# A change to a kernel

A Trainium2 kernel in raw Bass. Each change is traced through the code before it is run; then its result is given, and at the end why.

## The inputs

From the reference program:

~~~python
D_MODEL = 1024
BATCH = 1
SEQ = 512
DEPTH = 1
HEAD_DIM = 64
GROUP_WIDTH = D_MODEL // 4
MIX_WIDTH = 4 * GROUP_WIDTH
N_GROUP_HEADS = GROUP_WIDTH // HEAD_DIM
SHORT_CONV_K = 3
DSWA_CONFIGS = ((128, 1), (512, 4), (2048, 16))
POOL_WINDOWS = (2, 4, 8, 16)
POOL_GROUP = GROUP_WIDTH // len(POOL_WINDOWS)
ROPE_THETA = 500000.0
ROPE_DIM = HEAD_DIM // 4
Q_BLOCK = 128
MEM_LEN = 256
XA_HEADS = 4
XA_HEAD_DIM = D_MODEL // XA_HEADS
D_FF = ((8 * D_MODEL // 3 + 127) // 128) * 128
FFN_CONV_K = 3
RMS_EPS = 1e-6
NEG_INF = -1e30
FORGET_BIAS_INIT = 3.0
N_IN = 3 * GROUP_WIDTH + 3 * GROUP_WIDTH + 3 * GROUP_WIDTH + N_GROUP_HEADS + GROUP_WIDTH
DEPTH_2 = 2
N_A = DEPTH_2 // 2
N_B = DEPTH_2 - N_A
CHUNK = 128
D_GATE = D_MODEL
N_GROUPS = 8
GROUP_DIM = D_GATE // N_GROUPS
N_HEADS = 8
V_DIM = 2 * HEAD_DIM
QK_WIDTH = N_HEADS * 2 * HEAD_DIM
V_WIDTH = N_HEADS * V_DIM
D_FF_2 = int(math.ceil(8 * D_MODEL / 3 / 256) * 256)
EPS = 1e-6
_drawn_inputs = setup_inputs
def setup_inputs(seed=0):
    out = dict(first_inputs(seed))
    for name, value in second_inputs(seed + 1).items():
        if name != "x":
            out[name + "_2"] = value
    return out
def setup_inputs(seed=0):
    import zlib
    import numpy as np
    out = dict(_drawn_inputs(seed))
    spreads = {}
    factors = {'b_forget': 64.0,
     'pool_scale': 5.366,
     'g_xa': 8.0,
     'g_mem': 8.0,
     'g_ffn': 3.279,
     'b_norm_2': 3.349,
     'b_lambda_2': 5.808,
     'b_subln_2': 3.457}
    for name, (base, spread) in spreads.items():
        noise = np.random.default_rng([zlib.crc32(name.encode()), seed]).standard_normal(out[name].shape)
        drawn = base * np.exp(spread * noise) if base else spread * noise
        out[name] = __import__('jax').numpy.asarray(drawn.astype(out[name].dtype))
    for name, factor in factors.items():
        out[name] = (out[name] * factor).astype(out[name].dtype)
    return out
~~~

## The kernel

This version passes the check below. Parts that the changes do not touch are left out, as marked.

~~~python
import math
from contextlib import ExitStack
import numpy as np
import concourse.bass as bass
from concourse import mybir
F32 = mybir.dt.float32
F32R = mybir.dt.float32r
I32 = mybir.dt.int32
ALU = mybir.AluOpType
ACT = mybir.ActivationFunctionType
AX = mybir.AxisListType
P = 128
D = 1024
S = 512
KC = D // P
M = 256
MB = M // P
TB = S // P
HD = 64
FF = 2816
FC = FF // P
G = D // 4
GC = G // P
N_FORGET = G // HD
XA_HEADS = 4
XC = D // XA_HEADS // P
N_DIFF = 8
# ... lines 28 to 32 left out
ROPE_DIM = HD // 4
# ... lines 34 to 51 left out
FIRST = {}
N_UNITS = 0
for _name, _n in UNITS:
    FIRST[_name] = N_UNITS
# ... lines 56 to 72 left out
CAT = {}
N_CONSTS = 0
for _name, _n in CONSTS:
    CAT[_name] = N_CONSTS
# ... lines 77 to 84 left out
def bass_two_blocks(nc, weights, x_cols, mem_cols, positions, params, consts, dil_table, head_rows, alibi_table, head_picks,
# ... lines 86 to 89 left out
    def stage(name, *signals):
        return {s: sem(f"{name}_{s}") for s in signals}
# ... lines 92 to 100 left out
    with ctx:
        def sb(name, shape, dt=F32, where=ctx):
            return where.enter_context(nc.sbuf_tensor(name, shape, dt))
        x = sb("x", [P, KC, S])
        xg_hi = sb("xg_hi", [P, KC, S], F32R)
        xg_lo = sb("xg_lo", [P, KC, S], F32R)
# ... lines 107 to 117 left out
        con = sb("con", [P, N_CONSTS])
        sb("r_to_line", [P, LINE // 2])
        r_cols = sb("r_cols", [P, S])
        squares = sb("squares", [P, 2, S])
        square_sum = sb("square_sum", [P, S])
        lam_in = sb("lam_in", [P, 4 * HD])
        s_ctx = ExitStack()
        mix = dict(hi=sb("mix_hi", [P, KC, S], F32R, s_ctx), lo=sb("mix_lo", [P, KC, S], F32R, s_ctx))
        kv_ctx = ExitStack()
        xa = dict(hi=mix["hi"], lo=mix["lo"], k=sb("xa_k", [P, KC, M], F32, kv_ctx), v=sb("xa_v", [P, MB, D], F32, kv_ctx))
        kv_ctx.close()
        rope = dict(
# ... lines 130 to 136 stand in the diff
            dil=sb("dil", [P, BAND], F32, m_ctx),
            c_rows=sb("c_rows", [P, S], F32, m_ctx), nci=sb("nci", [P, TB, N_FORGET], F32, m_ctx))
        memory = dict(
            sq=sb("mem_sq", [P, 2, M], F32, m_ctx), acc=sb("mem_acc", [P, M], F32, m_ctx),
            diagonal=sb("mem_diagonal", [P, M], F32, m_ctx), rms_rows=sb("mem_rms_rows", [P, MB], F32, m_ctx),
            r_cols=sb("mem_r_cols", [P, M], F32, m_ctx), r_rows=sb("mem_r_rows", [P, MB], F32, m_ctx))
        m_top = ExitStack()
        rope.update(
# ... lines 145 to 167 left out
        for set_ in range(2):
            for part in ("qhi", "qlo", "khi", "klo"):
                at1[f"{part}{set_}"] = sb(f"at1_{part}{set_}", [P, S], F32R, m_ctx)
            at1[f"vhi{set_}"] = xg_hi[:, 6 + set_, :]
            at1[f"vlo{set_}"] = xg_lo[:, 6 + set_, :]
        m_ctx.close()
        def turned_probs(t):
            if t // 2 % 2 == 0:
                return xg_hi[:, 4 + t % 2, :], xg_lo[:, 4 + t % 2, :]
            if t // 8 < 2 * GC - 1:
                return mix["hi"][:, KC - 2 + t % 2, :], mix["lo"][:, KC - 2 + t % 2, :]
# ... lines 179 to 184 stand in the diff
            return (square_sum[:] if c < 6 else mix["proj"][:, 0, :])[:, c % 2 * M:(c % 2 + 1) * M]
        c_ctx = ExitStack()
        xa.update(q=sb("xa_q", [P, KC, S], F32, c_ctx))
        at2 = attention_buffers("at2", c_ctx, XC * S, XC * M, MB * XC * P, 3, M, MB * S)
        c_ctx.close()
        s_ctx.close()
        f_ctx = ExitStack()
        ffn = dict(
# ... lines 193 to 195 left out
            gate=sb("gate", [P, S], F32, f_ctx), h=sb("hid", [P, S], F32, f_ctx))
# ... lines 197 to 245 left out
        ps = ctx.enter_context(nc.psum_tensor("ps", [P, 8, S], F32))
        ident = con[:, CAT["ident"]:CAT["ident"] + P]
        ones = con[:, CAT["ones"]:CAT["ones"] + P]
# ... lines 249 to 251 left out
        loads = stage("loaded", "input", "second", "rest", "con", "early", "tables", "later")
        N_EARLY, N_TABLES, N_MEM, N_SPATIAL_TABLES = 2, 3, 5, 2
# ... lines 254 to 258 left out
        used = sem("units_used")
        x_ready = sem("x_ready")
        xg_hi_ready = sem("xg_hi_ready")
        xg_ready = sem("xg_ready")
        sq_ready = sem("squares_ready")
# ... lines 264 to 270 left out
        w_in = stage("w_in", "evacuated", "v_ready")
        gate = stage("gate", "steps", "abs_exp", "c", "turned", "rows")
        rot = stage("rope", "steps", "trig", "swapped", "prod", "prod_cos", "done")
# ... lines 274 to 287 left out
        GATED = {"gu0": 0, "gu1": FC}
# ... lines 289 to 293 left out
        EARLY = tuple(name for name, _ in UNITS if name.endswith("_early"))
# ... lines 295 to 297 left out
        finals = stage("final", "pairs", "r_rows", "diagonal", "spread", "scaled", "stored", "copied", "late")
        NORM = {"mix": 0, "xa": 1, "ffn": 2, "first": 3, "a": 4, "ffn0": 5, "kv": 6, "ffn1": 7, "final": 8}
        SPLIT = {"mix": 0, "xa": 1, "ffn": 2, "first": 3, "ffn0": 4, "kv": 5, "ffn1": 6}
        POOL_RESULTS = (0, 1)
        HALF = (slice(0, S // 2), slice(S // 2, S))
        final = dict(squares=result, diagonal=square_sum[:], gained=squares, copy=r_cols[:])
        FINAL_BANKS = [(6 + b) % 8 for b in range(TB)]
# ... lines 305 to 312 stand in the diff
        @block.sync
        def _(sp):
            sp.dma_start(par[:], params).then_inc(loads["input"], 16)
            sp.dma_start(x[:, 0:2, :], x_cols[:, 0:2, :]).then_inc(loads["input"], 16)
            sp.dma_start(w_raw[:, 0, :], weights[0]).then_inc(w_loaded[0], 16)
            sp.dma_start(x[:, 2:KC // 2, :], x_cols[:, 2:KC // 2, :]).then_inc(loads["second"], 16)
            sp.dma_start(x[:, KC // 2:, :], x_cols[:, KC // 2:, :]).then_inc(loads["rest"], 16)
            sp.dma_start(w_raw[:, 1, :], weights[1]).then_inc(w_loaded[1], 16)
            def rows(u):
# ... lines 322 to 343 left out
            def row_pairs(u0):
                for f in range(LAST):
                    u, k, half = u0 + f, 2 * (f // 2), slice(S * (f % 2), S * (f % 2 + 1))
# ... lines 347 to 350 left out
            done = 2
            for name, n in UNITS:
                if name in RESIDUALS or name in EARLY:
# ... lines 354 to 358 left out
                    done = FIRST[name] + n
            rows_of(done, N_UNITS)
            for c in range(len(POOL_RESULTS), KC):
                sp.wait_ge(finals["scaled"], c + 1 - len(POOL_RESULTS))
                sp.dma_start(out[:, c, :], result[:, c, :]).then_inc(finals["stored"], 16)
            sp.wait_ge(finals["stored"], 16 * KC)
        @block.tensor
        def _(pe):
# ... lines 367 to 480 left out
            def input_sums():
                pe.wait_ge(loads["con"], 16)
# ... lines 483 to 487 left out
            pe.wait_ge(w_in["evacuated"], 2)
            for p in range(OPENING, OPENING + 2):
                panel(u0 + p, None, ps[:, p % 2, :], xg_hi, xg_lo)
            with pe.Fori(0, 4) as i:
                for s in range(2):
                    p = OPENING + 2 + s
                    pe.wait_ge(w_in["evacuated"], at(p - 1, i, 2))
# ... lines 495 to 500 left out
            for p in (15, 16):
                pe.wait_ge(w_in["evacuated"], p - 1)
# ... lines 503 to 512 left out
            for u in range(u0 + 17, u0 + 21):
                values(u0 + 17, u, xg_hi, xg_lo, TB, (4, 5, 6, 7), 2)
                if u == u0 + 18:
                    pe.wait_ge(loads["tables"], 16 * N_TABLES)
                    pe.wait_ge(w_in["evacuated"], 17)
# ... lines 518 to 521 left out
            pe.wait_ge(gate["c"], 1)
            for b in range(TB):
                mm = nc.tensor.matmul(ps[:, 2, b * N_FORGET:(b + 1) * N_FORGET], mix["c_rows"][0:N_FORGET, b * P:(b + 1) * P],
                                      ident[0:N_FORGET, 0:N_FORGET], start=True, stop=True)
            mm.then_inc(gate["turned"], 1)
            pe.wait_ge(mix_ready, 4)
            def early_unit(t):
                for j in (2 * t, 2 * t + 1):
                    if j == 1:
                        pe.wait_ge(gate["rows"], 1)
                    if j >= 4:
                        pe.wait_ge(early["added"], ADDED["w_out_early"] + j - 1)
                    early_column("w_out_early", j, MIX_EARLY_BANKS[j], mix["hi"], mix["lo"])
            early_unit(0)
            pe.wait_ge(w_in["v_ready"], TB)
            def gate_rows(h):
                if h == 2:
# ... lines 539 to 546 stand in the diff
                b = t % 8 // 2
                if t % 8 == 0:
                    pe.wait_ge(a1["staged"], t // 8 + 1)
                if t >= 2:
                    pe.wait_ge(a1["least"], t)
                w = P * (b + 1)
                qh, ql, kh, kl = group_buffers(t, ("qhi", "qlo", "khi", "klo"))
                block_ = slice(b * P, (b + 1) * P)
                for k, (q_, k_) in enumerate(((qh, kh), (qh, kl), (ql, kh))):
                    for h in range(2):
                        rows = slice(HD * h, HD * h + HD)
                        mm = nc.tensor.matmul(ps[:, h, 0:w], q_[rows, block_], k_[rows, 0:w], start=k == 0, stop=k == 2)
                        if k == 2:
                            mm.then_inc(a1["scores"], 1)
            def turn(t):
# ... lines 562 to 566 left out
                mm.then_inc(a1["turned"], 1)
# ... lines 568 to 584 left out
            def memory_half(t):
                m, half = t // 2, t % 2
                u = FIRST["mem_k"] + m
                if half == 0:
                    pe.wait_ge(w_ready, u + 1)
                    if m == 0:
                        pe.wait_ge(mem["lo"], KC)
                        pe.wait_ge(gate["rows"], 1 + N_FORGET)
                    if 2 <= m < KC:
                        pe.wait_ge(mem["k_ready"], m - 1)
                if m == KC:
                    pe.wait_ge(mem["k_ready"], KC - 1 + half)
                if m == KC + 4:
                    pe.wait_ge(mem["v_ready"], 1 + half)
# ... lines 599 to 608 left out
                if half:
                    mm.then_inc(used, 1)
# ... lines 611 to 655 left out
            def weigh(h):
# ... lines 657 to 661 left out
                for d in range(XC):
                    for j in range(MB):
                        vc = slice((j * XC + d) * P, (j * XC + d + 1) * P)
                        pc = slice(j * S, (j + 1) * S)
# ... lines 666 to 806 left out
            def head_spread(h, bank):
# ... lines 808 to 811 left out
                pick = head_picks_r[:, h % 4 * P:(h % 4 + 1) * P]
                nc.tensor.matmul(ps[:, bank, :], pick, hi, start=True, stop=False)
                nc.tensor.matmul(ps[:, bank, :], pick, lo, start=False, stop=True).then_inc(a3["spread"], 1)
            def first_columns(h):
# ... lines 816 to 820 left out
                for j in range(2):
                    wh, wl = tile(u % 2, 2 * h + j)
                    mm = product(ps[:, 3 if j else 7, :], wh, wl, da["xb_hi"][:, h, :], da["xb_lo"][:, h, :], h == 0, h == LAST - 1)
                    if h == LAST - 1:
                        mm.then_inc(used if j else early["first"], 1)
# ... lines 826 to 829 left out
            def diff_item(n):
                def scores(n):
# ... lines 832 to 839 left out
                    for k, (q_, k_) in enumerate(((qh, kh), (qh, kl), (ql, kh))):
                        for h in range(2):
                            rows = slice(HD * h, HD * h + HD)
# ... lines 843 to 846 left out
                def turn(n):
# ... lines 848 to 857 left out
                    mm.then_inc(a3["turned"], 1)
                def weigh(n):
# ... lines 860 to 866 left out
                    last = 2 * pair + 1
# ... lines 868 to 877 left out
                if n >= 12 and n % TB == 0 and n // TB - 3 < N_DIFF - 1 and n != 28:
                    head_sums(n // TB - 3)
                if n == 30:
                    pe.wait_ge(a3["normed"], 4)
                    head_sums(4)
                if n == 25:
                    heads_turned(0, 3)
                if n == 26:
                    pe.wait_ge(kv["qk"], 2 * N_DIFF)
# ... lines 887 to 892 stand in the diff
                    head_spread(3, 2)
                p = EARLY_PANELS + n // 2
                if p < 2 * N_DIFF:
                    if n % 2 == 0 and n:
                        pe.wait_ge(kv["qk"], p)
                    half_panel(qk0 + p, ps[:, 7, :], *qk_input(p), n % 2)
# ... lines 899 to 905 left out
            pe.wait_ge(a3["least"], 8 * N_DIFF)
# ... lines 907 to 916 left out
            head_spread(7, 1)
            into_residual("bo", KC, 4, da["xb_hi"], da["xb_lo"], a3["out_lo"], lambda k: k + 1,
                          {0: (a3["pt"], 4 * N_DIFF), 2: (a3["out"], N_DIFF + 1), 3: (early["added"], ADDED["bo_early"] + KC - 1),
                           4: (a3["normed"], N_DIFF), 7: (early["added"], ADDED["bo_early"] + KC)}, LAST)
            st = ffn_stages["gu"]
            hidden("gu1", "ffn1", st, 4)
# ... lines 923 to 937 stand in the diff
            for _ in range(2):
                nc.tensor.matmul(ps[:, 3, 0:P], ident, ident, start=True, stop=True)
            for bank in (2, 3):
                for b in range(TB):
                    pe.wait_ge(finals["diagonal"], b + 1)
                    mm = nc.tensor.matmul(ps[:, bank, b * P:(b + 1) * P], ones, final["diagonal"][:, b * P:(b + 1) * P],
                                          start=True, stop=True)
                mm.then_inc(finals["spread"], 1)
        @block.scalar
        def _(act):
            def split(u, i=None):
                if u >= N_UNITS:
                    return
                act.wait_ge(w_loaded[u % 2], at(16 * (u // 2 + 1), i, 16))
                if u >= 2:
                    act.wait_ge(used, at(u - 1, i, 2))
                nc.scalar.activation(w_hi[:, u % 2, :], w_raw[:, u % 2, :], ACT.Copy).then_inc(w_hi_ready, 1)
            def norm_input(norm, gain, finals_only=False, first_split=None):
                n = NORM[norm]
                for c in range(KC):
                    act.wait_ge(x_ready, KC * (n - 1) + c + 1)
                    if not finals_only:
                        nc.scalar.activation(xg_hi[:, c, :], x[:, c, :], ACT.Copy, scale=column(gain, c)).then_inc(xg_hi_ready, 1)
# ... lines 961 to 965 left out
                    if finals_only and c == KC - 1:
                        nc.scalar.activation(lam_dot[:], lam_exp[:], ACT.Sqrt)
                        for half in range(2):
                            if half:
                                act.wait_ge(x_ready, KC * n + 1)
                            nc.scalar.activation(final["squares"][:, c, HALF[half]], x[:, c, HALF[half]],
                                                 ACT.Square).then_inc(sq_ready, 1)
                        continue
                    to = final["squares"][:, c, :] if finals_only else squares[:, c % 2, :]
                    nc.scalar.activation(to, x[:, c, :], ACT.Square).then_inc(sq_ready, 1)
                    if finals_only and c in POOL_RESULTS:
                        nc.scalar.activation(final["gained"][:, POOL_RESULTS.index(c), :], x[:, c, :], ACT.Copy,
                                             scale=column("g_final", c)).then_inc(finals["copied"], 1)
# ... lines 979 to 1017 left out
            act.wait_ge(loads["input"], 2 * 16)
            u0 = FIRST["w_in"]
            for c in range(KC):
                if c == 2:
                    act.wait_ge(loads["second"], 16)
                if c == KC // 2:
                    act.wait_ge(loads["rest"], 16)
                nc.scalar.activation(xg_hi[:, c, :], x[:, c, :], ACT.Copy, scale=column("g_mix", c)).then_inc(xg_hi_ready, 1)
                if c == 0:
                    act.wait_ge(w_loaded[0], 16)
                    nc.scalar.activation(w_hi[:, 0, 0:S], w_raw[:, 0, 0:S], ACT.Copy).then_inc(first_half, 1)
                if c == 1:
                    nc.scalar.activation(w_hi[:, 0, S:], w_raw[:, 0, S:], ACT.Copy).then_inc(w_hi_ready, 1)
                if c == KC // 2:
                    act.dma_start(con[:], consts).then_inc(loads["con"], 16)
            split(u0 + 1)
            for c in range(KC):
# ... lines 1035 to 1038 left out
                nc.scalar.activation(squares[:, c % 2, :], x[:, c, :], ACT.Square).then_inc(sq_ready, 1)
# ... lines 1040 to 1045 left out
            def memory_fetch(half):
                if half:
                    act.wait_ge(mem["sq"], KC // 2)
                act.dma_start(squares[:].rearrange("p a t -> p (a t)"),
                              mem_cols[:, 4 * half:4 * half + 4, :].rearrange("p c t -> p (c t)")).then_inc(loads["later"], 16)
            def memory_squares(half):
                act.wait_ge(loads["later"], 16 * (half + 1))
# ... lines 1053 to 1060 left out
            with act.Fori(0, 3) as i:
# ... lines 1062 to 1065 left out
            act.wait_ge(w_in["evacuated"], 1)
            nc.scalar.activation(rope["g1"][0:N_FORGET, :], mix["proj"][0:N_FORGET, 0, :], ACT.Abs,
                                 bias=column("b_forget", 0, slice(0, N_FORGET))).then_inc(gate["abs_exp"], 1)
            act.wait_ge(gate["abs_exp"], 1)
            nc.scalar.activation(rope["g2"][0:N_FORGET, :], rope["g1"][0:N_FORGET, :], ACT.Exp, scale=-1.0).then_inc(gate["abs_exp"], 1)
            split(u0 + 11)
            memory_squares(1)
# ... lines 1073 to 1100 stand in the diff
                nc.scalar.activation(mix["hi"][:, c, :], mix["proj"][:, 1 + c, :], ACT.Copy).then_inc(small["hi"], 1)
            for c in range(GC):
                act.wait_ge(small["product"], c + 1)
                nc.scalar.activation(mix["hi"][:, GC + c, :], ps[:, c, :], ACT.Copy, scale=column("pool_scale", c)).then_inc(small["hi"], 1)
            split(u0 + 21)
            split(u0 + 22)
# ... lines 1107 to 1112 stand in the diff
                act.wait_ge(gate["turned"], h + 2)
                nc.scalar.activation(mix["proj"][:, 1 + h, :], ps[:, 6 + h % 2, :], ACT.Copy).then_inc(gate["rows"], 1)
            act.wait_ge(mem["sq"], KC)
            act.wait_ge(r_ready, 1)
            act.wait_ge(gate["c"], 1)
            act.dma_start(squares[:].rearrange("p a t -> p (a t)"), mem_cols[:, 0:4, :].rearrange("p c t -> p (c t)")
                          ).then_inc(loads["later"], 16)
            act.dma_start(square_sum[:], mem_cols[:, 4:6, :].rearrange("p c t -> p (c t)")).then_inc(loads["later"], 16)
            act.dma_start(mix["proj"][:, 0, :], mem_cols[:, 6:8, :].rearrange("p c t -> p (c t)")).then_inc(loads["later"], 16)
            act.wait_ge(rot["done"], 4)
            act.wait_ge(w_in["evacuated"], 17)
            act.wait_ge(w_in["v_ready"], TB)
            act.wait_ge(used, FIRST["w_in"] + 2 * KC + 5)
            def stage_part(g, name, src, scale):
                to = at1[f"{name}{g % 2}"].rearrange("p (a n) -> p a n", a=src.shape[1])
                return nc.scalar.activation(to, src, ACT.Copy, scale=scale).then_inc(a1["staged_hi"], 1)
# ... lines 1129 to 1145 left out
            def hi(t):
                act.wait_ge(a1["turned"], t + 1)
# ... lines 1148 to 1150 left out
                nc.scalar.activation(turned_probs(t)[0][:, 0:w], ps[:, 2 + t % 2, 0:w], ACT.Copy).then_inc(a1["pt_hi"], 1)
            def output(g):
                act.wait_ge(a1["pv"], 8 * (g + 1))
                for h in range(2):
                    rows = slice(HD * h, HD * h + HD)
                    nc.scalar.activation(mix["hi"][rows, 4 + g, :], ps[0:HD, 4 + h, :], ACT.Copy).then_inc(a1["out_hi"], 1)
            def memory_in(c):
                if c == 0:
                    act.wait_ge(loads["later"], N_MEM * 16)
                nc.scalar.activation(mem_split(xg_hi, c), mem_input(c), ACT.Copy, scale=column("g_mem", c)).then_inc(mem["hi"], 1)
            def memory_out(t):
                m = t // 2 - 1
                if t % 2 == 0 and 0 <= m < 2 * KC:
                    if m in (KC + 3, KC + 7):
                        h = (m - KC) // 4
                        act.wait_ge(mem["r"], 1)
                        for b in range(MB):
                            if b == 0:
                                act.wait_ge(mem["values"], h + 1)
                            else:
                                act.wait_ge(used, FIRST["mem_k"] + m + 1)
# ... lines 1172 to 1200 left out
            def stage_part(g, name, src, scale):
                to = at2[f"{name}{g % 2}"][:].rearrange("p (a n) -> p a n", a=src.shape[1])
# ... lines 1203 to 1220 left out
            def hi(t):
# ... lines 1222 to 1225 left out
                to = at2["pt_hi"][:, h % 2, :].rearrange("p (j n) -> p j n", j=MB)[:, :, b * P:(b + 1) * P]
# ... lines 1227 to 1344 left out
            def swiglu(name, norm, base):
                st, done = ffn_stages["gu"], GATED[name]
# ... lines 1347 to 1478 left out
        def _(dve):
            def split(u, i=None):
                if u >= N_UNITS:
                    return
                dve.wait_ge(w_hi_ready, at(u + 1, i, 2))
                nc.vector.tensor_tensor(w_lo[:, u % 2, :], w_raw[:, u % 2, :], w_hi[:, u % 2, :].bitcast(F32),
                                        ALU.subtract).then_inc(w_ready, 1)
# ... lines 1486 to 1503 left out
            def into_residual(name, n, norm, gain, bank0, done=0):
# ... lines 1505 to 1516 left out
                for j in range(KC):
                    if j % 2:
                        dve.wait_ge(used, u0 + n - LAST + j // 2 + 1)
                    else:
                        dve.wait_ge(proj_sums, KC // 2 * RESIDUALS.index(name) + j // 2 + 1)
                    for part in HALF if gain is None and j == KC - 1 else (slice(0, S),):
                        nc.vector.tensor_tensor(x[:, j, part], ps[:, (bank0 + j) % 8, part], x[:, j, part],
                                                ALU.add).then_inc(x_ready, 1)
# ... lines 1525 to 1531 left out
            def early_sum(name, j, bank):
                if j % 2:
                    dve.wait_ge(used, FIRST[name] + j // 2 + 1)
                else:
                    dve.wait_ge(early["first"], FIRSTS[name] + j // 2 + 1)
                nc.vector.tensor_tensor(x[:, j, :], ps[:, bank, :], x[:, j, :], ALU.add).then_inc(early["added"], 1)
            nc.vector.memset(squares[:, 0, 0:2 * P], 0.0).then_inc(idle, 1)
            for c in range(KC):
                if c == 0:
                    dve.wait_ge(loads["input"], 2 * 16)
                if c == 1:
                    dve.wait_ge(first_half, 1)
                    nc.vector.tensor_tensor(w_lo[:, 0, 0:S], w_raw[:, 0, 0:S], w_hi[:, 0, 0:S].bitcast(F32),
                                            ALU.subtract).then_inc(first_half, 1)
                if c == 2:
                    dve.wait_ge(w_hi_ready, 1)
                    nc.vector.tensor_tensor(w_lo[:, 0, S:], w_raw[:, 0, S:], w_hi[:, 0, S:].bitcast(F32),
                                            ALU.subtract).then_inc(w_ready, 1)
                    dve.wait_ge(loads["second"], 16)
                if c == KC // 2:
                    dve.wait_ge(loads["rest"], 16)
# ... lines 1553 to 1555 left out
            dve.wait_ge(loads["early"], 16 * N_EARLY)
            for h in range(2):
                a, b = (lam_in[:, (2 * h + k) * HD:(2 * h + k + 1) * HD] for k in range(2))
                nc.vector.tensor_tensor_reduce(a, a, b, 1.0, 0.0, ALU.mult, ALU.add, lam_dot[:, h:h + 1]).then_inc(lams["dots"], 1)
# ... lines 1560 to 1564 left out
            u0 = FIRST["w_in"]
            split(u0 + 5)
            def input_panel(p):
                dve.wait_ge(used, u0 + p + 1)
                scaled(mix["proj"][:, p, :], OPENING_BANKS[p] if p < OPENING else p % 2, w_in["evacuated"])
                if p >= 4:
                    split(u0 + p + 2)
            counted = [0]
            def step(ins, s):
                counted[0] += 1
                ins.then_inc(s, 1)
                dve.wait_ge(s, counted[0])
            rope_sign = con[:, CAT["rope_perm"] + P - 1:CAT["rope_perm"] + P]
# ... lines 1578 to 1586 stand in the diff
            step(nc.vector.tensor_scalar(turns, turns, -ROUNDER, None, ALU.add), rot["steps"])
            step(nc.vector.scalar_tensor_tensor(out=red, in0=turns, scalar=-TURN_1, in1=ang, op0=ALU.mult, op1=ALU.add), rot["steps"])
            input_panel(OPENING)
            for part in (TURN_2, TURN_3, TURN_4):
                step(nc.vector.scalar_tensor_tensor(out=red, in0=turns, scalar=-part, in1=red, op0=ALU.mult, op1=ALU.add), rot["steps"])
            input_panel(OPENING + 1)
            step(nc.vector.tensor_scalar(red, red, PI_BELOW, -PI_BELOW, ALU.min, ALU.max), rot["steps"])
            step(nc.vector.scalar_tensor_tensor(out=ang, in0=red, scalar=-1.0, in1=red, op0=ALU.mult, op1=ALU.max), rot["steps"])
            step(nc.vector.tensor_scalar(ang, ang, -1.0, math.pi / 2, ALU.mult, ALU.add), rot["steps"])
            for p in range(OPENING + 2, 9):
                input_panel(p)
# ... lines 1598 to 1603 stand in the diff
                if p == 0:
                    step(nc.vector.tensor_scalar(g3, g2, 2.0, None, ALU.add), gate["steps"])
                    step(nc.vector.reciprocal(g1, g3), gate["steps"])
                if p == 1:
                    step(nc.vector.tensor_tensor(g3, g2, g1, ALU.mult), gate["steps"])
                    step(nc.vector.tensor_tensor(g4, g3, g3, ALU.mult), gate["steps"])
                if p == 2:
                    step(nc.vector.tensor_scalar(g1, g4, 1.0 / 15, None, ALU.mult), gate["steps"])
                if 2 <= p < 5:
                    for k in (13 - 4 * (p - 2), 11 - 4 * (p - 2)):
                        step(nc.vector.scalar_tensor_tensor(out=g1, in0=g1, scalar=1.0 / k, in1=g4, op0=ALU.add,
                                                            op1=ALU.mult), gate["steps"])
                if p == 5:
                    step(nc.vector.scalar_tensor_tensor(out=g1, in0=g1, scalar=1.0, in1=g3, op0=ALU.add, op1=ALU.mult),
                         gate["steps"])
                    step(nc.vector.tensor_scalar(g2, mix["proj"][0:N_FORGET, 0, :], column("b_forget", 0, slice(0, N_FORGET)),
                                                 0.0, ALU.add, ALU.min), gate["steps"])
                if p == 6:
                    step(nc.vector.scalar_tensor_tensor(out=g2, in0=g1, scalar=-2.0, in1=g2, op0=ALU.mult, op1=ALU.add),
                         gate["steps"])
                    step(nc.vector.memset(g3, 1.0), gate["steps"])
                if p == 7:
                    nc.vector.tensor_tensor_scan(mix["c_rows"][0:N_FORGET, :], g3, g2, 0.0, ALU.mult, ALU.add).then_inc(gate["c"], 1)
            def rotated(c):
# ... lines 1628 to 1640 stand in the diff
                scaled(mix["proj"][:, 9 + p, :], 1 - p % 2, w_in["evacuated"])
                split(u0 + 11 + p)
                gate_steps(p)
                if p == 5:
                    dve.wait_ge(mem["rms"], 1)
                    nc.vector.reciprocal(memory["r_rows"][:], memory["rms_rows"][:]).then_inc(mem["r"], 1)
                    dve.wait_ge(mem["r"], 1)
                    for b in range(MB):
                        nc.vector.tensor_scalar(memory["diagonal"][:, b * P:(b + 1) * P], ident, memory["r_rows"][:, b:b + 1], None,
# ... lines 1650 to 1655 left out
            for c in range(GC):
                dve.wait_ge(small["hi"], c + 1)
                nc.vector.tensor_tensor(mix["lo"][:, c, :], mix["proj"][:, 1 + c, :], mix["hi"][:, c, :].bitcast(F32),
                                        ALU.subtract).then_inc(mix_ready, 1)
            for c in range(GC):
                dve.wait_ge(small["hi"], GC + c + 1)
                nc.vector.scalar_tensor_tensor(out=mix["lo"][:, GC + c, :], in0=ps[:, c, :], scalar=column("pool_scale", c),
                                               in1=mix["hi"][:, GC + c, :].bitcast(F32), op0=ALU.mult,
                                               op1=ALU.subtract).then_inc(mix_ready, 1)
            split(u0 + 21)
            dve.wait_ge(used, u0 + 21)
            for b in range(TB):
                nc.vector.tensor_scalar(mix["v"][:, b, :], ps[:, 4 + b, :], r_rows[:, b:b + 1], None,
                                        ALU.mult).then_inc(w_in["v_ready"], 1)
            split(u0 + 22)
            dve.wait_ge(rot["done"], 4)
            dve.wait_ge(w_in["v_ready"], TB)
# ... lines 1673 to 1679 left out
            def stage_qk(g):
                s, c = g % 2, g // 2
                stage_part(g, 3 * g + 1, "q", mix["proj"][:, 9 + 4 * s + c:10 + 4 * s + c, :], -HD ** -0.5)
                stage_part(g, 3 * g + 2, "k", mix["proj"][:, 11 + 4 * s + c:12 + 4 * s + c, :], None).then_inc(a1["staged"], 1)
# ... lines 1684 to 1686 left out
            def least(t):
                b = t % 8 // 2
                w = P * (b + 1)
                if t >= 3:
                    dve.wait_ge(a1["turned"], t - 2)
# ... lines 1692 to 1694 left out
                else:
                    dve.wait_ge(loads["tables"], 16 * N_TABLES)
# ... lines 1697 to 1714 left out
            def output(g):
                for h in range(2):
                    dve.wait_ge(a1["out_hi"], 2 * g + h + 1)
                    rows = slice(HD * h, HD * h + HD)
                    ins = nc.vector.tensor_tensor(mix["lo"][rows, 4 + g, :], ps[0:HD, 4 + h, :], mix["hi"][rows, 4 + g, :].bitcast(F32),
# ... lines 1720 to 1804 left out
                    nc.vector.tensor_tensor(xa["lo"][:, XC * h + d, :], ps[:, 4 + d, :], xa["hi"][:, XC * h + d, :].bitcast(F32),
                                            ALU.subtract).then_inc(a2["out"], 1)
# ... lines 1807 to 1855 left out
                nc.vector.tensor_tensor(chunk(ffn["lo"], at(done, i, 1)), ffn["h"][:],
                                        chunk(ffn["hi"], at(done, i, 1)).bitcast(F32), ALU.subtract).then_inc(st["hid"], 1)
# ... lines 1858 to 1888 left out
            for g in range(N_SPATIAL):
                wg = sg["w"][:, g * P:(g + 1) * P]
                ins = nc.vector.tensor_tensor(wg, wg, con[:, CAT["keep"]:CAT["keep"] + P], ALU.mult)
# ... lines 1892 to 1958 left out
                nc.vector.tensor_tensor(sg["lo"][:, g, :], sg["u"][:, g, :], sg["hi"][:, g, :].bitcast(F32),
                                        ALU.subtract).then_inc(a_in["ready"], 1)
# ... lines 1961 to 1994 left out
            def swiglu(name, norm, base):
                st, done = ffn_stages["gu"], GATED[name]
# ... lines 1997 to 2009 left out
                    nc.vector.tensor_tensor(chunk(ffn["lo"], at(0, i, 1)), ffn["h"][:], chunk(ffn["hi"], at(0, i, 1)).bitcast(F32),
                                            ALU.subtract).then_inc(st["hid"], 1)
# ... lines 2012 to 2121 left out
            def heads_lo(g):
                hi, lo = token_rows(g)
                dve.wait_ge(a3["rms"], 4 * g + 4)
                nc.vector.tensor_tensor(lo, ps[0:4, 3 if g == 0 else 0, :], hi.bitcast(F32), ALU.subtract).then_inc(a3["rms"], 1)
# ... lines 2126 to 2129 left out
            def head_lo(h):
# ... lines 2131 to 2135 left out
                nc.vector.tensor_tensor(da["xb_lo"][:, h, :], da["o"][:, h, :], da["xb_hi"][:, h, :].bitcast(F32),
                                        ALU.subtract).then_inc(a3["out_lo"], 1)
# ... lines 2138 to 2149 left out
            output_column(7)
            head_normed(6, 0)
            head_normed(7, 1)
            head_lo(6)
            head_lo(7)
            split(FIRST["bo"] + 1)
            dve.wait_ge(early["added"], ADDED["bo_early"] + KC)
# ... lines 2157 to 2162 stand in the diff
                dve.wait_ge(finals["r_rows"], pair + 1)
                for b in (2 * pair, 2 * pair + 1):
                    nc.vector.tensor_scalar(final["diagonal"][:, b * P:(b + 1) * P], ident, r_rows[:, b:b + 1], None,
                                            ALU.mult).then_inc(finals["diagonal"], 1)
            dve.wait_ge(finals["spread"], 1)
            for c in range(len(POOL_RESULTS), KC):
                nc.vector.scalar_tensor_tensor(out=result[:, c, :], in0=x[:, c, :], scalar=column("g_final", c), in1=ps[:, 2, :],
                                               op0=ALU.mult, op1=ALU.mult).then_inc(finals["scaled"], 1)
        @block.gpsimd
        def _(pool):
            def sum_squares(norm, sums=square_sum):
                n = NORM[norm]
                for c in range(KC):
                    k = KC * n + c
                    pool.wait_ge(sq_ready, k + 1)
                    if c == 0:
                        nc.gpsimd.tensor_copy(sums[:], squares[:, 0, :]).then_inc(summed, 1)
                    else:
                        pool.wait_ge(summed, k)
                        nc.gpsimd.tensor_tensor(sums[:], sums[:], squares[:, c % 2, :], ALU.add).then_inc(summed, 1)
            nc.gpsimd.memset(rope["pad"][:, 0:16], 0.0).then_inc(small["steps"], 1)
            pool.wait_ge(loads["rest"], 16)
            pool.dma_start(rope["pos"][:], positions).then_inc(loads["early"], 16)
            pool.dma_start(lam_in[:], lambdas).then_inc(loads["early"], 16)
            pool.dma_start(rope["pool_w"][:], pool_blocks).then_inc(loads["tables"], 16)
            pool.dma_start(rope["heads"][:], head_rows).then_inc(loads["tables"], 16)
            pool.dma_start(mix["dil"][:], dil_table).then_inc(loads["tables"], 16)
            sum_squares("mix")
            counted = [1]
            def step(ins):
                counted[0] += 1
                ins.then_inc(small["steps"], 1)
                pool.wait_ge(small["steps"], counted[0])
            pool.wait_ge(small["steps"], 1)
            u = rope["pad"]
            for c in range(GC):
                pool.wait_ge(w_in["evacuated"], 4 + 3 * c)
# ... lines 2200 to 2207 left out
                nc.gpsimd.tensor_tensor(mix["proj"][:, 1 + c, :], b_, rope["win"][:, 0:S], ALU.mult).then_inc(small["steps"], 1)
                pool.wait_ge(small["steps"], counted[0])
                pool.sem_inc(small["conv"], 1)
            for c in range(KC):
# ... lines 2212 to 2214 left out
                else:
                    pool.wait_ge(mem["summed"], c)
                    nc.gpsimd.tensor_tensor(memory["acc"][:], memory["acc"][:], memory["sq"][:, c % 2, :], ALU.add).then_inc(mem["summed"], 1)
            for c in range(GC):
                pool.wait_ge(w_in["evacuated"], 8 + c)
                s1, s2 = rope["win"], rope["win2"]
                step(nc.gpsimd.tensor_copy(u[:, 16:], mix["proj"][:, 7 + c, :]))
                step(nc.gpsimd.tensor_tensor(s1[:, 1:], u[:, 1:], u[:, 0:S + 15], ALU.add))
                step(nc.gpsimd.tensor_tensor(s2[:, 3:], s1[:, 3:], s1[:, 1:S + 14], ALU.add))
                if c:
                    step(nc.gpsimd.tensor_tensor(s1[:, 7:], s2[:, 7:], s2[:, 3:S + 12], ALU.add))
                    step(nc.gpsimd.tensor_tensor(s2[:, 15:], s1[:, 15:], s1[:, 7:S + 8], ALU.add))
                for h, t in enumerate((s1, s2)):
                    rows = slice(HD * h, HD * h + HD)
                    step(nc.gpsimd.tensor_scalar(rope["z"][rows, c, :], t[rows, 16:], column("inv_window", c, rows), None, ALU.mult))
                    step(nc.gpsimd.tensor_tensor(rope["z"][rows, c, 0:16], t[rows, 16:32],
                                                 con[rows, CAT["inv_count"] + 16 * c:CAT["inv_count"] + 16 * c + 16], ALU.mult))
                counted[0] += 1
# ... lines 2233 to 2238 stand in the diff
                    b, h = m // 2, m % 2
                    w = P * (b + 1)
                    pool.wait_ge(a1["least"], at(8 + m - 1 if m >= 2 else 1, c, 16))
                    to = mix["proj"][:, 5 + m % 2, 0:w]
                    nc.gpsimd.tensor_tensor(to, mix["proj"][:, bass.ds(1 + h + c * 2, 1), 0:w].rearrange("p a n -> p (a n)"),
                                            mix["nci"][:, b, bass.ds(h + c * 2, 1)].to_broadcast([P, w]), ALU.add).then_inc(a1["bias_steps"], 1)
                    pool.wait_ge(a1["bias_steps"], at(m + 1, c, 8))
                    to = mix["proj"][:, 5 + m % 2, w - P:w]
                    nc.gpsimd.tensor_tensor(to, to, causal, ALU.add).then_inc(a1["bias"], 1)
# ... lines 2248 to 2252 left out
            pool.wait_ge(loads["later"], (N_MEM + N_SPATIAL_TABLES + 1) * 16)
            pool.wait_ge(kv["zero"], 1)
            pool.wait_ge(kv["v"], 8)
            def parts_of(set_, n_split, c, *parts):
                for k, (name, src) in enumerate(parts):
                    n = src.shape[1]
                    hi, lo = (at3[f"{name}{half}{set_}"][:].rearrange("p (a n) -> p a n", a=n) for half in ("hi", "lo"))
                    nc.gpsimd.tensor_tensor(hi, src, da["zero"][:].unsqueeze(2).to_broadcast(src.shape),
                                            ALU.add).then_inc(a3["staged_hi"], 1)
# ... lines 2262 to 2264 left out
                    ins = nc.gpsimd.tensor_tensor(lo, src, hi.bitcast(F32), ALU.subtract)
# ... lines 2266 to 2291 left out
            for h in range(POOL_LOW):
                pool.wait_ge(a3["out_hi"], h + 1)
                nc.gpsimd.tensor_tensor(da["xb_lo"][:, h, :], da["o"][:, h, :], da["xb_hi"][:, h, :].bitcast(F32),
                                        ALU.subtract).then_inc(a3["out_lo"], 1)
            stage_v(1, None, N_DIFF - 2, 3 * N_DIFF - 1)
            sum_squares("ffn1")
            for c in range(1, KC - 1):
                pool.wait_ge(sq_ready, KC * NORM["final"] + c + 1)
                if c > 1:
                    pool.wait_ge(finals["pairs"], c - 1)
                total = final["squares"][:, 0, :]
                nc.gpsimd.tensor_tensor(total, total, final["squares"][:, c, :], ALU.add).then_inc(finals["pairs"], 1)
            pool.wait_ge(finals["copied"], len(POOL_RESULTS) + 1)
            for k, c in enumerate(POOL_RESULTS):
                nc.gpsimd.tensor_tensor(result[:, c, :], final["gained"][:, k, :], final["copy"], ALU.mult).then_inc(finals["late"], 1)
# ... lines 2307 to 2322 left out
def _constants():
    con = np.zeros((P, N_CONSTS), np.float32)
# ... lines 2325 to 2328 left out
    half = ROPE_DIM // 2
# ... lines 2330 to 2348 left out
    heads = np.zeros((P, N_FORGET, P), np.float32)
# ... lines 2350 to 2355 left out
def _lay_out(i):
    a = {n: np.asarray(v) for n, v in i.items()}
    w_in = a["w_in"][0]
    g3 = 3 * G
    gate0 = 9 * G
    gate = np.zeros((D, P), np.float32)
# ... lines 2362 to 2388 left out
    half = ROPE_DIM // 2
# ... lines 2390 to 2396 left out
    con, dil, alibi, heads, picks = _constants()
# ... lines 2398 to 2422 left out
~~~

## The check

Each version is built for the chip and then run in the instruction-level simulator with its race detector on. The run must end, and the outputs must be finite and agree with the reference within bounds. A version can fail by a data race, a semaphore race, a deadlock, NaN or inf, wrong values, a read of memory that it has not written, or a refusal by the build. The simulator fills memory that was never written with NaN and refuses most reads of bytes that still belong to an earlier tile.

## Change 1, to the kernel above

~~~diff
--- before.py
+++ after.py
@@ -130,7 +130,9 @@
             pos=sb("pos", [P, S], I32, s_ctx), ang=sb("ang", [P, S], F32, s_ctx),
             turns=sb("turns", [P, S], F32, s_ctx), red=sb("red", [P, S], F32, s_ctx),
             cos=sb("cos", [P, S], F32, s_ctx), sin=sb("sin", [P, S], F32, s_ctx),
-            prod=sb("rope_prod", [P, S], F32, s_ctx), heads=sb("heads", [P, N_FORGET * P], F32, s_ctx))
+            heads=sb("heads", [P, N_FORGET * P], F32, s_ctx))
+        def swapped(c):
+            return rope[("turns", "red", "ang", "turns")[c]][:]
         m_ctx = ExitStack()
         mix.update(
             proj=sb("proj", [P, 17, S], F32, m_ctx), v=sb("mix_v", [P, TB, 2 * G], F32, m_ctx),
@@ -179,6 +181,9 @@
             return (at1["khi0"], at1["klo0"]) if t % 2 else (at1["qhi0"], at1["qlo0"])
         def mem_split(to, c):
             return to[:, c // 2, c % 2 * M:(c % 2 + 1) * M]
+        def gate_halves():
+            rows = slice(0, N_FORGET)
+            return xg_hi[rows, 5, :], xg_hi[rows, 4, :], xg_lo[rows, 4, :]
         def mem_input(c):
             if c < 4:
                 return squares[:, c // 2, c % 2 * M:(c % 2 + 1) * M]
@@ -305,8 +310,9 @@
         OPENING_BANKS = (0, 1, 4, 5, 6)
         OPENING = len(OPENING_BANKS)
         IDLE_PRODUCTS = 13
+        IDLE_CLOSE = 4
         POOL_LOW = 3
-        IDLE_TURNS = {4 * N_DIFF - 9: 6, 4 * N_DIFF - 8: 5}
+        IDLE_TURNS = {4 * N_DIFF - 9: 6, 4 * N_DIFF - 8: 2}
         ROWS = {"mix": 0, "first": 1, "a": 2, "kv": 3}
         MIX_EARLY_BANKS = (3, 2, 4, 5, 4, 5, 4, 5)
         block = ctx.enter_context(nc.Block())
@@ -539,8 +545,12 @@
                     pe.wait_ge(gate["rows"], 1)
                 if h >= 2:
                     pe.wait_ge(gate["rows"], h)
-                nc.tensor.matmul(ps[:, 6 + h % 2, :], rope["heads"][0:N_FORGET, h * P:(h + 1) * P],
-                                 mix["c_rows"][0:N_FORGET, :], start=True, stop=True).then_inc(gate["turned"], 1)
+                if h == 0:
+                    pe.wait_ge(gate["c"], 2)
+                pick, hi, lo = gate_halves()
+                nc.tensor.matmul(ps[:, 6 + h % 2, :], pick[:, h * P:(h + 1) * P], hi, start=True, stop=False)
+                nc.tensor.matmul(ps[:, 6 + h % 2, :], pick[:, h * P:(h + 1) * P], lo, start=False,
+                                 stop=True).then_inc(gate["turned"], 1)
             def group_buffers(t, names):
                 return (at1[f"{name}{t // 8 % 2}"] for name in names)
             def scores(t):
@@ -887,6 +897,8 @@
                     head_spread(0, 7)
                 if n == 27:
                     head_spread(1, 3)
+                    for _ in range(4):
+                        nc.tensor.matmul(ps[:, 2, 0:P], ident, ident, start=True, stop=True)
                     pe.wait_ge(a3["normed"], 1)
                     head_spread(2, 7)
                 if n == 28:
@@ -923,15 +935,14 @@
             into_residual("down1", FC, 6, ffn["hi"], ffn["lo"], st["hid"], lambda k: FC + k + 1,
                           {0: (r_ready, NORM["ffn1"] + 1), 6: (st["scaled"], 4 * FC - 1), 7: (st["scaled"], 4 * FC)})
             pe.wait_ge(x_ready, KC * (NORM["final"] - 1) + TB)
-            pe.wait_ge(finals["pairs"], KC - 2)
-            for b in range(TB):
-                nc.tensor.matmul(ps[:, FINAL_BANKS[b], 0:1], final["squares"][:, 0, b * P:(b + 1) * P], ones[:, 0:1],
-                                 start=True, stop=False)
+            pe.wait_ge(x_ready, KC * (NORM["final"] - 1) + 6)
+            for _ in range(IDLE_CLOSE):
+                nc.tensor.matmul(ps[:, 3, 0:P], ident, ident, start=True, stop=True)
             for b in range(TB):
                 if b % 2 == 0:
-                    pe.wait_ge(sq_ready, KC * (NORM["final"] + 1) + b // 2)
+                    pe.wait_ge(finals["pairs"], KC - 1 + b // 2)
                 mm = nc.tensor.matmul(ps[:, FINAL_BANKS[b], 0:1], final["squares"][:, KC - 1, b * P:(b + 1) * P], ones[:, 0:1],
-                                      start=False, stop=True)
+                                      start=True, stop=True)
                 if b % 2:
                     mm.then_inc(sums_ready, 1)
             pe.wait_ge(x_ready, KC * NORM["final"] + 1)
@@ -1073,28 +1084,30 @@
             split(u0 + 12)
             def exchange(c):
                 act.wait_ge(w_in["evacuated"], 10 + c)
-                if c:
-                    act.wait_ge(rot["done"], c)
+                if c == 0:
+                    act.wait_ge(rot["trig"], 2)
+                if c == 3:
+                    act.wait_ge(rot["done"], 1)
                 half = ROPE_DIM // 2
                 for h in range(P // HD):
                     for k in range(2):
                         to, src = (slice(h * HD + i * half, h * HD + (i + 1) * half) for i in (k, 1 - k))
-                        act.dma_start(rope["prod"][to, :], mix["proj"][src, 9 + c, :]).then_inc(rot["swapped"], 16)
-            act.wait_ge(rot["steps"], 13)
+                        act.dma_start(swapped(c)[to, :], mix["proj"][src, 9 + c, :]).then_inc(rot["swapped"], 16)
+            act.wait_ge(rot["steps"], 11)
             nc.scalar.activation(rope["sin"][:], rope["red"][:], ACT.Sin).then_inc(rot["trig"], 1)
             nc.scalar.activation(rope["cos"][:], rope["ang"][:], ACT.Sin).then_inc(rot["trig"], 1)
-            exchange(0)
-            with act.Fori(1, 3) as i:
-                split(u0 + 11, i)
-                split(u0 + 12, i)
+            for c in range(3):
+                exchange(c)
+                split(u0 + 13 + c)
+            split(u0 + 16)
             act.wait_ge(mem["sums"], 1)
             nc.scalar.activation(memory["rms_rows"][:], ps[:, 5, M:M + MB], ACT.Sqrt, bias=column("eps"),
                                  scale=1.0 / D).then_inc(mem["rms"], 1)
             split(u0 + 17)
             act.wait_ge(mem["sums"], 2)
             nc.scalar.activation(memory["r_cols"][:], ps[:, 5, 0:M], ACT.Copy).then_inc(mem["rms"], 1)
+            exchange(3)
             for u in range(18, 21):
-                exchange(u - 17)
                 split(u0 + u)
             for c in range(GC):
                 act.wait_ge(small["conv"], c + 1)
@@ -1107,6 +1120,11 @@
             act.wait_ge(gate["turned"], 1)
             nc.scalar.activation(mix["nci"][:].rearrange("p b h -> p (b h)"), ps[:, 2, 0:TB * N_FORGET], ACT.Copy,
                                  scale=-1.0).then_inc(gate["rows"], 1)
+            act.wait_ge(loads["tables"], 16 * N_TABLES)
+            act.wait_ge(used, FIRST["w_in"] + 2 * KC + 5)
+            pick, hi, _ = gate_halves()
+            nc.scalar.activation(pick, rope["heads"][0:N_FORGET, :], ACT.Copy).then_inc(gate["abs_exp"], 1)
+            nc.scalar.activation(hi, mix["c_rows"][0:N_FORGET, :], ACT.Copy).then_inc(gate["abs_exp"], 1)
             def gate_rows(h):
                 if h == 0:
                     act.wait_ge(mix_ready, 4)
@@ -1578,9 +1596,6 @@
             ang, turns, red = rope["ang"][:], rope["turns"][:], rope["red"][:]
             for p in range(OPENING):
                 input_panel(p)
-            step(nc.vector.memset(rope["prod"][:], 0.0), rot["steps"])
-            dve.wait_ge(loads["con"], 16)
-            step(nc.vector.tensor_reduce(rope_sign, con[:, CAT["rope_perm"]:CAT["rope_perm"] + P - 1], AX.X, ALU.add), rot["steps"])
             step(nc.vector.tensor_copy(ang, rope["pos"][:]), rot["steps"])
             step(nc.vector.tensor_scalar(ang, ang, column("inv_freq"), None, ALU.mult), rot["steps"])
             step(nc.vector.tensor_scalar(turns, ang, 1.0 / TWO_PI, ROUNDER, ALU.mult, ALU.add), rot["steps"])
@@ -1598,6 +1613,8 @@
             dve.wait_ge(lams["exps_done"], 1)
             nc.vector.tensor_scalar(lam[:], lam_exp[:, 0:1], lam_exp[:, 1:2], LAMBDA_INIT, ALU.subtract,
                                     ALU.add).then_inc(lams["exps_done"], 1)
+            dve.wait_ge(loads["con"], 16)
+            step(nc.vector.tensor_reduce(rope_sign, con[:, CAT["rope_perm"]:CAT["rope_perm"] + P - 1], AX.X, ALU.add), rot["steps"])
             counted[0] = 0
             g1, g2, g3, g4 = (t[0:N_FORGET, :] for t in (rope["g1"], rope["g2"], rope["g3"], rope["g4"]))
             def gate_steps(p):
@@ -1628,13 +1645,14 @@
                 pc = mix["proj"][:, 9 + c, :]
                 if c == 0:
                     dve.wait_ge(rot["trig"], 2)
-                dve.wait_ge(rot["swapped"], 16 * 4 * (c + 1))
-                nc.vector.scalar_tensor_tensor(out=rope["prod"][:], in0=rope["prod"][:], scalar=rope_sign,
+                dve.wait_ge(rot["swapped"], 16 * 4 * (4 if c == 3 else 3))
+                prod = swapped(c)
+                nc.vector.scalar_tensor_tensor(out=prod, in0=prod, scalar=rope_sign,
                                                in1=rope["sin"][:], op0=ALU.mult, op1=ALU.mult).then_inc(rot["prod"], 1)
                 nc.vector.tensor_tensor(pc, pc, rope["cos"][:], ALU.mult).then_inc(rot["prod_cos"], 1)
                 dve.wait_ge(rot["prod_cos"], c + 1)
                 dve.wait_ge(rot["prod"], c + 1)
-                nc.vector.tensor_tensor(pc, pc, rope["prod"][:], ALU.subtract).then_inc(rot["done"], 1)
+                nc.vector.tensor_tensor(pc, pc, prod, ALU.subtract).then_inc(rot["done"], 1)
             dve.wait_ge(gate["abs_exp"], 2)
             for p in range(8):
                 dve.wait_ge(used, u0 + 10 + p)
@@ -2157,6 +2175,12 @@
             into_residual("bo", LAST, "ffn1", "ffn_norm1", 4)
             swiglu("gu1", "ffn1", 4)
             into_residual("down1", FC, "final", None, 6)
+            for half in range(2):
+                if half == 0:
+                    dve.wait_ge(finals["pairs"], KC - 2)
+                dve.wait_ge(sq_ready, KC * (NORM["final"] + 1) + half)
+                last = final["squares"][:, KC - 1, HALF[half]]
+                nc.vector.tensor_tensor(last, last, final["squares"][:, 0, HALF[half]], ALU.add).then_inc(finals["pairs"], 1)
             for pair in range(TB // 2):
                 dve.wait_ge(rms_ready, NORM["final"] + pair + 1)
                 nc.vector.reciprocal(r_rows[:, 2 * pair:2 * pair + 2], rms_rows[:, 2 * pair:2 * pair + 2]).then_inc(finals["r_rows"], 1)
@@ -2233,6 +2257,9 @@
                 nc.gpsimd.tensor_tensor(rope["z"][:, c, :], rope["z"][:, c, :], u[:, 16:], ALU.subtract).then_inc(small["steps"], 1)
                 pool.wait_ge(small["steps"], counted[0])
                 pool.sem_inc(small["pooled"], 1)
+            _, hi, lo = gate_halves()
+            pool.wait_ge(gate["abs_exp"], 4)
+            nc.gpsimd.tensor_tensor(lo, mix["c_rows"][0:N_FORGET, :], hi.bitcast(F32), ALU.subtract).then_inc(gate["c"], 1)
             pool.wait_ge(gate["rows"], 1 + N_FORGET)
             with pool.Fori(0, GC) as c:
                 for m in range(8):
~~~

### Trace

1. The hunks, in the diff's order.
 - `rope_prod` leaves `s_ctx`; `swapped(c)` names `turns, red, ang, turns`.
 - `gate_halves()` names rows 0..3 of `xg_hi` chunks 5 and 4, and `xg_lo` chunk 4.
 - `IDLE_CLOSE` is 4; one idle count falls from 5 to 2.
 - PE gate products: F32R hi and lo into banks 6/7, with `gate["c"]` at 2.
 - Four idle products go into bank 2 at `n == 27`.
 - Final sums: the two-part accumulation becomes one product per block, gated by `finals["pairs"]` 7 and 8, with idle products in bank 3.
 - ACT exchanges are reordered; the steps wait is 11.
 - ACT copies `pick` and `hi` (`abs_exp` 3, 4).
 - DVE: memset removed, sign reduction moved, `rotated` waits for 192 or 256, two final adds.
 - Pool writes `lo` and raises `gate["c"]` to 2.

2. Does the removal of the zero fill leave unset or harmful rows? The DMAs write only the rotary rows of each head. The other rows of `turns`, `red` and `ang` were written in full by the range reduction, so no NaN comes from unwritten bytes. The product then multiplies them by `sin`. Non-rotary rows need a zero `inv_freq`; the constant's lines are left out, but the old form relied on the `cos` of those rows leaving `pc` intact, which fits angle 0 and therefore sin 0. Finite times zero is zero.

3. Are the three targets free? The steps are copy, scale, two on `turns`, one on `red`, three parts, clamp, absolute value and final `ang`: 11, matching `act.wait_ge(rot["steps"], 11)`. The sign reduction is the twelfth and `counted[0]` reaches 12 before its reset. `exchange(0)` waits for `rot["trig"]` 2, so the reads of `red` and `ang` by both Sin activations are complete before `exchange(1)` and `exchange(2)`. `exchange(3)` reuses `turns` after `rot["done"]` 1, which follows the first subtraction.

4. Can a swap count be met by the wrong DMAs? Each exchange has 2 x 2 DMAs, 64 in all. The first three give 192, and items 0, 1 and 2 wait for all 192. The fourth cannot start until `done` is 1, itself behind the 192 wait, so 192 means all twelve landed. Item 3 waits for 256. The sums close.

5. Does the new exchange order deadlock? `exchange(2)` waits for `evacuated` 12, the scaling at `p == 2`. That needs unit `u0 + 11`, split before `exchange(0)`. DVE's `split(u0 + 12)` at `p == 1` needs ACT's split 12, also earlier. `exchange(3)` waits for `done` 1 before ACT's split 18, as the old `exchange(1)` did. The calls of `rotated` are in omitted lines; a call before `p == 2` is not shown and no fault is drawn from it.

6. Are the gate halves free and ordered? ACT waits for `used` at `w_in + 21`, the last value product reading `xg_hi` and `xg_lo`, then raises `abs_exp` to 3 and 4. Pool waits for 4 and writes `lo`; PE waits for `gate["c"]` 2, which also implies `pick`. Both parts are produced as F32R by compute engines, SBUF to SBUF, legal for Pool. `turned_probs(0)` later writes chunk 4; the interleaving of those calls is left out.

7. Do the final sums count? Pool adds c = 1..6, so `pairs` reaches 6, and DVE waits for `KC - 2 = 6`. The two halves wait for `sq_ready` 72 and 73, then raise `pairs` to 7 and 8. PE waits 7 at b = 0 and 8 at b = 2. Each product has `start=True, stop=True`, correct since the partial sum is now inside the operand. Bank 3 holds column j = 5 of a start at bank 6; `x_ready` +6 covers its evacuation. The bank 2 idle products at `n == 27` sit in a region whose neighbours are partly omitted.

8. What does removing 2 KiB from `s_ctx` move? The order of allocation is `mix_hi`, `mix_lo`, then `xa_k` and `xa_v` in `kv_ctx`, which is closed, then `rope` from the same address. `xa_k` is `KC * M * 4 = 8192` bytes per partition; `xa_v` is `MB * D * 4 = 8192`. The pair ends at offset 16384.
 The old `rope` in `s_ctx` has `pos, ang, turns, red, cos, sin, rope_prod`, each 2048, and `heads`, `4 * 128 * 4 = 2048`: eight buffers, 16384 bytes. It exactly reserved the room of `xa_k` and `xa_v`. The new one has seven, 14336 bytes.

9. Who is placed at offset 14336? First `proj` in `m_ctx`: `proj[:, 0, :]` covers 14336..16383. It holds the last memory columns, read by `memory_in`; K products wait for `mem["lo"]` at KC, so V writes come after these reads. That overlap closes.
 Then, with `m_ctx` closed, `xa.update(q=sb("xa_q", [P, KC, S], F32, c_ctx))` is placed above what `s_ctx` still holds. It now starts at 14336. `xa_q[:, 0, :]` is 2048 bytes, 14336..16383. In `xa_v`, which starts at 8192, those bytes are offset 6144..8191: `v[:, 1, 512:1024]`. Omitted lines 145 to 167 show no s_ctx allocation in the printed part, and the exact old match says that none was relied on.

10. Are both live together? K and V come from the memory units, run during mix attention. Query chunk 0 is projected later, from the x that the mix residual completes. Cross attention has 4 heads, each `XC * P = 256` columns of V. Columns 512..1023 belong to heads 2 and 3, memory block 1. Staging goes to `at2[f"{name}{g % 2}"]`, two sets, so head 2 can be staged only after head 0 has used its set. Head 0 needs query chunk 0, already written. So staging for heads 2 and 3 reads query values in place of half of V. They are finite, and the semaphore chains order write before read, so the result is wrong rather than missing. No printed line restores V or moves `xa_q`.

11. Weighing: the rotation counts, gate products and final sums close on printed lines. The certain fault is the lost 2048-byte reservation, which puts query chunk 0 over V block 1 of heads 2 and 3 on every schedule. An ownership complaint or a race over the same bytes is possible, but the aliasing of closed contexts is used throughout and the accesses are chained, so the forecast is finite wrong values.

Verdict before the run: it gives wrong values (chance of passing: 17 in 100).

### Result

The version read memory that it had not written, or went out of bounds.

~~~text
RuntimeError: Attempt to read data for sbuf tensor xa_v (id: 29) accessed memory that's potentially conflicting with
  - xa_q (line 103, 
~~~

## Trying a fix

Steps 8 to 10 found it. The message's `xa_v` (id: 29) is the tensor read; line 103, given for `xa_q`, is the shared `sb` return. The message is cut there. The lost 2048 bytes make them overlap, so `s_ctx` needs that reservation back.

~~~diff
--- before.py
+++ after.py
@@ -131,5 +131,5 @@
             turns=sb("turns", [P, S], F32, s_ctx), red=sb("red", [P, S], F32, s_ctx),
             cos=sb("cos", [P, S], F32, s_ctx), sin=sb("sin", [P, S], F32, s_ctx),
-            heads=sb("heads", [P, N_FORGET * P], F32, s_ctx))
+            kv_room=sb("kv_room", [P, S], F32, s_ctx), heads=sb("heads", [P, N_FORGET * P], F32, s_ctx))
         def swapped(c):
             return rope[("turns", "red", "ang", "turns")[c]][:]
~~~

Eight buffers of 2048 bytes fill 16384 again, so `xa_q` starts where `xa_v` ends, and `heads` and `proj` regain their old offsets. The space total is that of the passing kernel, and no semaphore count moves. The reserved bytes are never accessed under that name. The remaining risk is a fault hidden behind this read: the idle products in bank 2 at `n == 27` or the final sums, both beside omitted lines. A pass is likely. Chance of passing: 84 in 100.

The patched version passed the check.

The pass confirms that 2048 bytes under `kv_room` close the overlap of `xa_q` with `xa_v`; the patched version was not run on a chip. This cures the fault: query chunk 0 and V no longer share bytes. It adds no ordering and gives up only the space that `rope_prod` had freed. That `xa_q` starts exactly where `xa_v` ends also rests on lines 145 to 167, which are left out; the message and the pass agree with it. The idle products in bank 2 and the final sums passed with the rest, and no run tested either alone.

## Why change 1 failed

The check refuses most reads of bytes that conflict with the ownership of another tensor. Its text names bytes that still belong to an earlier tile; the message shows the same refusal for a read through the earlier name `xa_v`, where the bytes conflict with the later `xa_q`. Finite values there do not make such a read acceptable. Before the change, the eighth 2048-byte buffer kept `xa_q` off V.

The code's addresses decide for a chip: the two tensors share 2048 bytes per partition. If query chunk 0 is written after V and before the last read of V, as the trace infers partly from omitted lines, half of V block 1 would be replaced by query values and the output would be wrong. Not run on a chip.

The trace in hindsight. Steps 8 to 10 reached the cause with the right bytes. Step 11 went wrong: "An ownership complaint or a race over the same bytes is possible, but the aliasing of closed contexts is used throughout". It assumed that the simulator would let the read finish and the comparison would fail. Step 10's "so the result is wrong rather than missing" and the verdict rest on the same assumption. The check's own text gives the simulator an ownership test, and the message shows that it stopped at the read of `xa_v`, before outputs were compared. Closed contexts elsewhere show only that bytes may be reused after their last read, not that an old name may be read after a new one took them.

Step 9 says omitted lines "show no s_ctx allocation in the printed part", which proves nothing about those lines; the message itself confirms the overlap. Step 10's claim that query chunk 0 comes after V rests partly on omitted lines and is likely, not shown.

To carry over. When a buffer is removed from a stack of contexts, add up in bytes what the remaining ones reserve against each tensor whose context was closed early but which is still read. Sharing the bytes is harmless when the uses are separate in time and a chain of waits orders them, as with `proj[:, 0, :]` in step 9. If a later tensor is written there after the old tensor's last write and before its last read, and a chain of waits orders them, forecast the ownership refusal at the read before wrong values, since the check refuses most such reads.
